# A change to a kernel

A Trainium2 kernel in raw Bass. Each change is traced through the code before it is run; then its result is given, and at the end why.

## The inputs

From the reference program:

~~~python
D_MODEL = 1024
BATCH = 1
SEQ = 512
DEPTH = 2
HEAD_DIM = 64
N_HEADS = 16
D_MIX = N_HEADS * HEAD_DIM
N_HEADS_A = 8
N_KV_A = 2
WINDOW = 128
N_HEADS_B = 4
MOBA_BLOCK = 256
MOBA_TOPK = 3
N_HEADS_C = 4
C_KV_LATENT = 128
N_IDX_HEADS = 4
IDX_DIM = 64
DSA_TOPK = 256
D_FF = 2816
N_BUCKETS = 32
MAX_DISTANCE = 128
RMS_EPS = 1e-6
Q_BLOCK = 128
A_Q = N_HEADS_A * HEAD_DIM
A_KV = N_KV_A * HEAD_DIM
B_QKV = N_HEADS_B * HEAD_DIM
C_Q = N_HEADS_C * HEAD_DIM
C_QIDX = N_IDX_HEADS * IDX_DIM
COL_SIZES = (A_Q, A_KV, A_KV, B_QKV, B_QKV, B_QKV, C_Q, C_KV_LATENT, C_QIDX, IDX_DIM, N_IDX_HEADS)
D_IN = A_Q + 2 * A_KV + 3 * B_QKV + C_Q + C_KV_LATENT + C_QIDX + IDX_DIM + N_IDX_HEADS
N_A_LAYERS = DEPTH // 2
N_B_LAYERS = DEPTH - N_A_LAYERS
A_HEADS = 8
A_HEAD_DIM = D_MODEL // A_HEADS // 2
B_HEADS = 16
B_HEAD_DIM = D_MODEL // B_HEADS
CONV_WIDTH = 3
SUBLN_EPS = 1e-5
NEG_INF = -1e30
_drawn_inputs = setup_inputs
def setup_inputs(seed=0):
    out = dict(first_inputs(seed))
    for name, value in second_inputs(seed + 1).items():
        if name != "x":
            out[name + "_2"] = value
    return out
def setup_inputs(seed=0):
    import zlib
    import numpy as np
    out = dict(_drawn_inputs(seed))
    spreads = {}
    factors = {'a_lam_q1_2': 3.794, 'a_lam_k1_2': 3.22, 'b_f_2': 25.896, 'b_norm_pre_2': 6.304}
    for name, (base, spread) in spreads.items():
        noise = np.random.default_rng([zlib.crc32(name.encode()), seed]).standard_normal(out[name].shape)
        drawn = base * np.exp(spread * noise) if base else spread * noise
        out[name] = __import__('jax').numpy.asarray(drawn.astype(out[name].dtype))
    for name, factor in factors.items():
        out[name] = (out[name] * factor).astype(out[name].dtype)
    return out
~~~

## The kernel

This version passes the check below. Parts that the changes do not touch are left out, as marked.

~~~python
import math
from contextlib import ExitStack
import numpy as np
import concourse.bass as bass
from concourse import mybir
T, D, F, P = 512, 1024, 2816, 128
DEPTH, HD = 2, 64
KT, NT = D // P, T // P
FB = F // P
HALVES = 2
FH = FB // HALVES
KH = KT // 2
BUCKETS, MAX_DIST, WINDOW = 32, 128, 128
D_IN, D_KVF = 2244, 2064
HA, HB, HC, HI = 8, 4, 4, 4
# ... lines 16 to 29 left out
MIX_Q = 10
KI_COLS = D_IN - W_IN_COLS[KI] * P
FG_ROW, FG_COLS = 96, 112
# ... lines 33 to 48 left out
NP = KT
# ... lines 50 to 52 left out
def pair_plan(stage, p):
    narrow = stage.startswith("mix") and p < HA // 2
    early = stage.startswith("mix") and p < (HA + HB) // 2
# ... lines 56 to 83 left out
def program(nc, A, out, stages):
# ... lines 85 to 87 left out
    UNIT, BASE = [], {}
# ... lines 89 to 97 left out
        BASE[name] = len(UNIT)
# ... lines 99 to 171 left out
    FF = {n: FB * i for i, n in enumerate(n for n in stages if n[:3] in ("ffn", "con"))}
    CV = {n: FB * i for i, n in enumerate(n for n in stages if n[:4] == "conv")}
    FAST = {n: i for i, n in enumerate(n for n in stages if kind(n) == "ffn")}
    FAST_FROM = [3, 0]
    PAIR, LOADED, fast_units = {}, {}, set()
    loaded = [0, 0]
    for n in FAST:
        for hf in range(HALVES):
            for j in range(FAST_FROM[hf], FH):
# ... lines 181 to 189 left out
    with ctx:
# ... lines 191 to 196 left out
        def put(name, shape, at=None, dt=f32):
            size = 4 * int(np.prod(shape[1:]))
            return nc.alloc_sbuf_tensor_at(name, shape, dt, offset=room(size) if at is None else at)
# ... lines 200 to 214 left out
        home = [[put(f"home_{part}{i}", [P, KT, P], bias_at + 4 * D * (2 * n + i), f32r) for i in range(2)]
                for n, part in enumerate(("hi", "lo"))]
# ... lines 217 to 363 left out
        acthi_ready, act_ready = sem("acthi_ready"), sem("act_ready")
# ... lines 365 to 399 left out
        def before_pair(name, hf, j):
            return (hf, j - 2) if j >= FAST_FROM[hf] + 2 else (0, FH - 1 - (j % 2)) if hf else None
# ... lines 402 to 411 left out
        def softmax_job(stage, n):
            if stage.startswith("mix"):
                lo = HD * (n % 2)
                q = proj[lo:lo + HD, QP + n // 2, :]
                if n < HA:
                    keys_of = proj[:, KA, :] if n // (HA // 2) == n % 2 else k_swap
                    return dict(q=q, k=keys_of[lo:lo + HD, :], window=True,
                                bias=lambda i: bias_win[:, n, NEAR - (P if i == 0 else NEAR):NEAR])
                h = n - HA
                k = proj[lo:lo + HD, KB + h // 2, :] if h < HB else k_sp[lo:lo + HD, :]
                return dict(q=q, k=k, window=False, bias=lambda i: bias_far[:, h, T - P * (i + 1):T])
            if stage == "diff":
                h, lo = n // 2, HD * (n % 2)
                return dict(q=proj[lo:lo + HD, h, :], k=proj[lo:lo + HD, KT + h, :], window=False,
                            bias=lambda i, h=h: bias_diff[:, h, T - P * (i + 1):T])
            lo = HD * (n % 2)
            return dict(q=proj[lo:lo + HD, 2 * KT + n // 2 % Q_RING, :], k=proj[lo:lo + HD, n // 2, :], window=False, decay=n,
# ... lines 429 to 453 left out
        gain_at, at = {}, 0
# ... lines 455 to 474 left out
        FOLLOW = {a: "diff" if b == "final" else b for a, b in NEXT.items() if b not in CHAINED}
        SQUARES = {n: acc for n in CHAINED}
        CONV_FF = {n: sum(FB for m in stages[:i] if kind(m) == "conv") for i, n in enumerate(stages)}
        def wait_x(eng, stage, k):
            if stage is None:
                eng.wait_ge(bank_free[k % 2], k // 2 + 1)
            elif stage in X_FIRST:
# ... lines 482 to 486 left out
        POOL_LOW = range(8, MIX_Q + NP + 2)
        ROUNDS = {4: 1, 5: 2, 6: 5, 7: 6, 8: 10, 9: 13, 10: 16}
        SLOT_ROUNDS = [19, 24, 29, 34, 41, 48]
        def lead(stage):
            return 3 if stage in MIX else 2
        block = ctx.enter_context(nc.Block())
        @block.sync
        def _(sp):
            def load(c, src, j=None):
                nk, cols = UNIT[c]
                if c >= 2:
                    sp.wait_ge(lo_ready, c - 1 if j is None else c - 1 + 2 * j)
                elif j is not None:
                    sp.wait_ge(lo_ready, c + 1 + 2 * (j - 1))
                sp.dma_start(raw[c % 2][:, 0:nk, 0:cols], src).then_inc(raw_full[c % 2], 16)
# ... lines 502 to 507 left out
            def kview(w, l):
                return w[l].rearrange("(k p) n -> p k n", p=P)
            def fast_gate(name, hf, j, w):
                p, prior, c = j % 2, before_pair(name, hf, j), BASE[name] + 30 * hf
                if prior is None:
                    if p == 1:
                        sp.wait_ge(lo_ready, c + 2 * FAST_FROM[0] - 1)
                    elif c:
# ... lines 516 to 518 left out
                elif hf and j == 1:
# ... lines 520 to 524 left out
            def fast_up(name, hf, j, w):
                p, prior, c = j % 2, before_pair(name, hf, j), BASE[name]
                if prior is not None:
                    sp.wait_ge(s_last, 2 * of_pair(name, *prior) + 1)
                    sp.wait_ge(lo_ready, c + 30 * prior[0] + 2 * prior[1] + 2)
                sp.dma_start(raw_up(name, j)[:, :, :],
                             w[:, :, (hf * FH + j) * P:(hf * FH + j + 1) * P]).then_inc(u_full[p], 16)
            def load_down(name, hf, n, down):
# ... lines 533 to 536 left out
                elif n == 1:
# ... lines 538 to 541 left out
            def copy_bias_row(n):
                r, h = divmod(n, 8)
                if n == 0:
                    sp.wait_ge(tab_one, 16 * 3)
                row = bass.AP(brow_one[r].ap().tensor, h * SPAN, [[0, P], [1, SPAN]])
# ... lines 547 to 556 stand in the diff
                        fast_up(name, 0, j, up)
                for n in range(KT):
                    load_down(name, 0, n, down)
                    if n == KT - 3:
                        fast_gate(name, 1, 0, gate)
                        fast_up(name, 1, 0, up)
                for j in range(1, FH):
                    fast_gate(name, 1, j, gate)
                    fast_up(name, 1, j, up)
# ... lines 566 to 570 left out
            def ff(name, up_a, up_b, down):
                for hf in range(HALVES):
                    c = BASE[name] + 30 * hf
                    first = hf * FH * P
                    with sp.Fori(1 if c == 0 else 0, FH) as j:
                        for s, w in enumerate((up_a, up_b)):
                            load(c + s, w[:, :, DS(first + P * j, P)], j)
                    c += 2 * FH
                    with sp.Fori(0, KT // 2) as j:
                        for s in range(2):
                            load(c + s, down[:, hf * FH:(hf + 1) * FH, DS(2 * P * j + P * s, P)], j)
            def columns(c, w, n):
                with sp.Fori(0, n // 2) as j:
                    for s in range(2):
                        load(c + s, w[:, :, DS(P * s + 2 * P * j, P)], j)
            sp.dma_start(xtok[:, :, :], A["x"][0].rearrange("(t p) d -> p t d", p=P)).then_inc(x_in, 16)
            load(0, kview(A["ffn1_w_gate"], 0)[:, :, 0:P])
            load(1, kview(A["ffn1_w_up"], 0)[:, :, 0:P])
            for n, g in enumerate(GAINS):
                rows = GAIN_ROWS.get(g, 1) * KT
                src = A[g].rearrange("l (k p) -> (l k) p", p=P) if len(A[g].shape) == 2 else \
                    A[g].rearrange("(k p) -> k p", p=P)
                sp.dma_start(gain_rows[gain_at[g, 0]:gain_at[g, 0] + rows, :], src).then_inc(gains_in, 16)
            sp.dma_start(few_rows[0:DEPTH, :], A["kv_norm_c"]).then_inc(rows_in, 16)
            sp.dma_start(few_rows[DEPTH:DEPTH + 1, :], A["a_subln_2"]).then_inc(rows_in, 16)
            for l in range(DEPTH):
                taps = A["ffn_conv_w_2"][l].rearrange("c (j p) -> (c j) p", p=P)
                sp.dma_start(conv_rows[2 * l][0:4 * FB, :], taps[0:4 * FB, :]).then_inc(rows_in, 16)
                sp.dma_start(conv_rows[2 * l + 1][0:2 * FB, :], taps[4 * FB:6 * FB, :]).then_inc(rows_in, 16)
                sp.dma_start(conv_rows[2 * l + 1][2 * FB:4 * FB, :],
                              A["ffn_conv_b_2"][l].rearrange("(j p) -> j p", p=P)).then_inc(rows_in, 16)
            load(2, kview(A["ffn1_w_gate"], 0)[:, :, P:2 * P])
            sp.wait_ge(consts, 1)
            sp.dma_start(table[2 * BUCKETS:3 * BUCKETS, 0:HA], A["rel_bias_table"][:, 0:HA]).then_inc(small_in, 16)
            sp.dma_start(table[0:BUCKETS, 8:16], A["rel_bias_table"][:, 8:16]).then_inc(small_in, 16)
            sp.dma_start(table[0:BUCKETS, 16:24], A["rel_bias_2"]).then_inc(small_in, 16)
            sp.dma_start(onehot[:, :], A["onehot"]).then_inc(small_in, 16)
            sp.dma_start(w_kvup[:, :, :], A["w_kv_up_c"].rearrange("l p n -> p l n")).then_inc(small_in, 16)
            sp.dma_start(sinks[:, :, :].rearrange("p l h -> p (l h)"),
# ... lines 610 to 615 stand in the diff
            for name in stages:
                l = int(name[-1]) if name[-1] in "01" else 0
                c = BASE[name]
                if kind(name) == "ffn":
                    w = name[:4]
                    fast_ff(name, kview(A[w + "_w_gate"], l), kview(A[w + "_w_up"], l), kview(A[w + "_w_down"], l))
                elif kind(name) == "mix":
                    w = kview(A["w_in"], l)
                    for i, b in enumerate(W_IN_ORDER):
                        cb = W_IN_COLS[b]
                        load(c + i, w[:, :, P * cb:P * cb + UNIT[c + i][1]])
                    columns(c + 18, kview(A["w_out"], l), KT)
                elif kind(name) == "diff":
                    w = kview(A["a_w_qkv_2"], 0)
# ... lines 630 to 632 left out
                    columns(c + 3 * KT, kview(A["a_w_o_2"], 0), KT)
                elif kind(name) == "fox":
                    w = A["w_kvf_2"].rearrange("(k p) n -> p k n", p=P)
                    load(c, w[:, :, D_KVF - FG_COLS:D_KVF])
                    columns(c + 1, w, KT)
                    values(c + 1 + KT, w[:, :, D:2 * D])
                    columns(c + 1 + 2 * KT, kview(A["b_w_q_2"], 0), KT)
                    columns(c + 1 + 3 * KT, kview(A["b_w_o_2"], 0), KT)
                elif kind(name) == "conv":
                    w = kview(A["ffn_w_in_2"], l)
                    ff(name, w[:, :, 0:F], w[:, :, F:2 * F], kview(A["ffn_w_out_2"], l))
# ... lines 644 to 648 left out
        def _(pool):
# ... lines 650 to 691 left out
            def weight_sums(name, hf, j):
                p, n = j % 2, of_pair(name, hf, j)
                up = [raw_up(name, j)[:, KH * i:KH * (i + 1), :].rearrange("p k f -> p (k f)") for i in range(2)]
                if j == FAST_FROM[hf]:
# ... lines 696 to 700 left out
                nc.gpsimd.tensor_tensor(s_two[:, 1, :], up[0], up[1], ALU.add).then_inc(s_made, 1)
# ... lines 702 to 705 left out
            def fast_ff(name):
                token_sums(name)
                for hf in range(HALVES):
# ... lines 709 to 711 left out
                    for j in range(FAST_FROM[hf], FH):
                        if j == FAST_FROM[hf]:
# ... lines 714 to 721 left out
            def sub_diagonal(u):
                pool.wait_ge(sub_inv, sub_set(u) + 1)
                if u >= 2:
                    pool.wait_ge(sub_spread, u - 1)
                nc.gpsimd.tensor_tensor(sub_diag_at(u).rearrange("p (t q) -> p t q", t=NT),
                                        ident[:, :].unsqueeze(1).broadcast_to([P, NT, P]),
                                        sub_var[:, u, :].unsqueeze(2).broadcast_to([P, NT, P]),
                                        ALU.mult).then_inc(sub_diag, 1)
            def pair_scale(stage, p):
                plan = PLAN[stage, p]
                for u, ph in enumerate(plan["used"]):
                    if ph not in plan["pool"]:
                        continue
                    pool.wait_ge(recip_ready, INVERTED[stage, p] + u + 1)
                    for x in range(2):
                        n = 2 * p + x
                        g, job = JOB[stage] + n, softmax_job(stage, n)
                        for i, _ in plan["phases"][ph]:
                            if i in plan["pool_tiles"]:
                                tile = ring_of(stage)[n % 4][:, plan["at"][i]:plan["at"][i] + keys(job, i)[1]]
                                ins = nc.gpsimd.tensor_scalar(tile, tile, recip[:, g % 4, i:i + 1], None, ALU.mult)
                        ins.then_inc(pn_ready, 1)
            def low(c):
                pool.wait_ge(lo_ready, c)
                pool.wait_ge(hi_ready, c + 1)
                nc.gpsimd.tensor_tensor(w_lo[c % 2][:, 0:KT, :], raw[c % 2][:, 0:KT, :],
                                        w_hi[c % 2][:, 0:KT, :].bitcast(f32), ALU.subtract).then_inc(lo_ready, 1)
            before = None
            for name in stages:
# ... lines 751 to 754 left out
                if name in MIX:
# ... lines 756 to 762 left out
                    for j, t in enumerate(T_ORDER):
                        if j == 2:
                            low(BASE[name] + POOL_LOW[0])
# ... lines 766 to 768 left out
                                                pattern=[[-1, P]], channel_multiplier=1).then_inc(score_masked, 1)
                        if MIX[name] == 0 and j < 2:
                            spread_bias(bias_far, 1, T, slice(2 * j + 4, 2 * j + 6), c + 7 + j)
                    for i in range(POOL_LOW[0] + 1, MIX_Q + lead(name)):
                        low(BASE[name] + i)
                    for p in range(NP):
                        if MIX_Q + p + lead(name) in POOL_LOW:
                            low(BASE[name] + MIX_Q + p + lead(name))
                        pair_scale(name, p)
                if name == "diff":
                    pool.wait_ge(tab_dram, 16 * 8 * 3)
                    if MIX:
                        pool.wait_ge(s_biased, NT * JOB[name])
                    for j in range(4):
                        spread_bias(bias_diff, 2, T, slice(2 * j, 2 * j + 2), BASE[name] + 5 + 2 * j)
                    c = BASE[name] + 2 * KT
                    for i in range(2, KT + 2):
                        low(c + i)
# ... lines 787 to 790 left out
                if name == "fox":
# ... lines 792 to 817 left out
                    for p in range(NP):
                        pair_scale(name, p)
# ... lines 820 to 833 left out
        def _(act):
            def hi(c, j=0, also=None, freed=None):
                if c >= len(UNIT):
                    return
                nk, cols = UNIT[c]
                if also is not None:
                    act.wait_ge(*also)
                if freed is not None:
                    act.wait_ge(*freed)
                elif c >= 2 and c not in THIRD and c not in HOMES:
                    act.wait_ge(mm_done, c - (3 if c - 2 in HOMES else 1) + 2 * j)
                act.wait_ge(raw_full[c % 2], 16 * RAW_N[c] + 16 * j)
                nc.scalar.activation(split_home(c)[0][:, 0:nk, 0:cols], raw[c % 2][:, 0:nk, 0:cols],
                                     ACT.Copy).then_inc(hi_ready, 1)
            def third_high(stage, c):
                act.wait_ge(pt_turned, TURNED[stage, NP - 2] + len(PLAN[stage, NP - 2]["steps"]))
                hi(c)
# ... lines 851 to 887 left out
            def part_copy(event, half):
                act.wait_ge(part_done, PARTS[event, half] + 1)
                tok = slice(0, T) if half is None else HALF[half]
# ... lines 891 to 904 left out
            def finish(name):
# ... lines 906 to 908 left out
                hi(c)
                hi(c + 1)
# ... lines 911 to 914 left out
                if following is None:
# ... lines 916 to 918 left out
                for half in range(2):
                    for k in range(KT):
# ... lines 921 to 923 left out
                        if half == 0 and k == 4:
                            half_root("post_" + name, 1)
                        if half == 1 and k == 1:
                            part_copy(following, 0)
                        if half == 1 and k == 4:
                            half_root(following, 0)
                        if half == 1 and k == 5:
                            hi(c + 2)
                spread_copy(following, 0)
            def act_high(jj):
                nc.scalar.activation(act_hi[:, DS(jj, 1), :], prod[:, :].rearrange("p (o n) -> p o n", o=1),
                                     ACT.Copy).then_inc(acthi_ready, 1)
            def down_parts(c, name, halves=False, last=False):
                if c + 2 in THIRD:
                    hi(c + 3)
                with act.Fori(1 if c + 2 in THIRD else 0, KT // 2 - 1) as j:
                    hi(*((c + 4, j - 1) if c + 2 in THIRD else (c + 2, j)))
                    hi(c + 3, j)
                if halves or last:
                    return
                hi(c + KT)
                follow = FOLLOW.get(name)
                if follow:
                    for k in range(KT - 1):
                        h_high(follow, k)
                hi(c + KT + 1)
                if follow:
# ... lines 951 to 957 stand in the diff
            def token_high(name, n):
                act.wait_ge(t_made, 4 * FAST[name] + n + 1)
                if n == 3:
                    act.wait_ge(mm_done, BASE[name] + 2 * FAST_FROM[0])
                dst = t_hi[:, n, :, :] if n < 3 else h_hi[:, 0:KH, HALF[1]]
                nc.scalar.activation(dst, t_raw[:, n, :, :], ACT.Copy).then_inc(thi_ready, 1)
            def gated_ff(name):
                a0 = FF[name]
                def silu(hf, j):
                    c = BASE[name] + 30 * hf
                    act.wait_ge(bank_free[0], XT_USES + c // 2 + 1 + j)
                    nc.scalar.activation(gated[:, :], gate_sum[j % 2][:, :], ACT.Silu).then_inc(silu_ready, 1)
                def product_high(hf, j):
                    c = BASE[name] + 30 * hf
                    act.wait_ge(bank_free[1], XT_USES + (c + 1) // 2 + 1 + j)
                    act_high(j)
                def raw_high(hf, j):
                    c, p = BASE[name] + 30 * hf, j % 2
                    if j == FAST_FROM[hf]:
                        act.wait_ge(mm_done, c + (2 * FAST_FROM[0] if hf == 0 else 0) - 1)
# ... lines 978 to 988 left out
                def sums_high(hf, j, second):
# ... lines 990 to 994 left out
                    if j == FAST_FROM[hf]:
                        act.wait_ge(lo_ready, c + (2 * FAST_FROM[0] if hf == 0 else 0))
# ... lines 997 to 1003 left out
                for hf in range(HALVES):
                    c = BASE[name] + 30 * hf
                    j0, down = FAST_FROM[hf], c + 2 * FH
                    if hf == 0:
                        early = name == stages[0]
                        silu(0, 0)
                        if early:
                            token_high(name, 0)
# ... lines 1012 to 1026 stand in the diff
                    sums_high(hf, j0, False)
                    if hf == 0:
                        part_of(0, j0, "P1", gate_sum[j0 % 2][:, HALF[0]], SUM_D[j0 % 2])
                        sums_high(0, j0, True)
                        product_high(0, 2)
                    for j in range(j0, FH):
                        more = j + 1 < FH
                        if j > j0:
                            silu(hf, j - 1)
# ... lines 1036 to 1042 left out
                        if j > j0:
                            product_high(hf, j - 1)
                        elif hf == 0:
                            token_high(name, 3)
                        if not more:
                            hi(down, freed=(prod_done, product_count(name, hf, j, "P6")))
# ... lines 1049 to 1051 left out
                    silu(hf, FH - 1)
                    hi(down + 1, freed=(mm_done, down))
                    product_high(hf, FH - 1)
# ... lines 1055 to 1057 left out
            def conv_ff(name):
                l = int(name[-1])
                def tap(dst, src, ch):
                    nc.scalar.activation(dst[:, :], src[:, :], ACT.Identity, bias=conv[:, l, 3, DS(ch, 1)],
                                         scale=conv[:, l, 2, DS(ch, 1)]).then_inc(tap_ready, 1)
# ... lines 1063 to 1069 stand in the diff
                            act.wait_ge(prod_ready, cv + j)
# ... lines 1071 to 1080 stand in the diff
                        if early and first:
                            hi(at + 4)
                        if early:
                            act.wait_ge(*made_v)
                        else:
                            hi(at + 3, jj, also=made_v)
# ... lines 1087 to 1089 left out
                        if early and first:
                            hi(at + 5)
                    for j in range(lead):
                        pair(j, first=(j == 0))
                    with act.Fori(lead, FH - 1) as j:
# ... lines 1095 to 1144 left out
            def pair_slots(stage, q0):
                for p in range(-1, NP):
# ... lines 1147 to 1149 left out
                    for part in range(3):
# ... lines 1151 to 1154 left out
                        if part == 0 and p + 1 + lead(stage) <= NP + 1:
                            hi(q0 + p + 1 + lead(stage))
# ... lines 1157 to 1171 left out
            def head_slots(q0):
                for v in range(-1, KT):
                    if v >= 1:
                        head_out(v - 1)
                    for part in range(3):
# ... lines 1177 to 1180 left out
                        if part == 0 and v + 3 <= KT + 1:
                            hi(q0 + v + 3)
# ... lines 1183 to 1193 left out
            for k in range(0, KT, 2):
                act.wait_ge(x_turned, k + 1)
                nc.scalar.activation(xres[:, k, :], bank[0][:, :], ACT.Copy).then_inc(bank_free[0], 1)
                if k == 2:
                    hi(0)
# ... lines 1199 to 1203 left out
            hi(1)
            def token_root():
                act.wait_ge(x_in, 16)
                for t in range(NT):
                    if t == 2:
                        hi(2)
# ... lines 1210 to 1230 left out
            for name in stages:
# ... lines 1232 to 1238 left out
                if name not in HALVED and name != stages[0]:
                    hi(c + 2)
                if name == stages[0]:
                    hi(c + 4)
                    token_spread()
                elif name in HALVED:
                    part_copy(name, 1)
                    hi(c + 3)
                    half_root(name, 1)
                    spread_copy(name, 1)
                else:
                    root("final" if name == "diff" else name, D)
                    hi(c + 3)
# ... lines 1252 to 1258 left out
                elif kind(name) == "mix":
                    l = MIX[name]
                    values = [v_win[:, :, :], v_blk[:, :, 0:P], v_blk[:, :, P:2 * P], v_sp[:, :, :]]
                    for i, cb in enumerate(W_IN_ORDER[0:MIX_Q + 1]):
                        if i >= 2:
                            hi(c + i + 2)
# ... lines 1265 to 1292 left out
                    pair_slots(name, c + MIX_Q)
                    down_parts(c + MIX_Q + NP, name)
                elif kind(name) == "diff":
                    for i in range(2, 2 * KT):
                        if i == KT + 3:
                            take_values(name, 0)
                        hi(c + i + 2)
# ... lines 1300 to 1304 left out
                elif kind(name) == "fox":
                    z, e, u, cq, ck = (t[FG_ROW:FG_ROW + 16, :] for t in fgate)
                    for i in range(1 + 2 * KT):
                        if i == KT + 4:
                            take_values(name, 0)
                        if i >= 2:
                            hi(c + i + 2)
# ... lines 1312 to 1330 left out
                elif kind(name) == "conv":
# ... lines 1332 to 1340 left out
        def _(dve):
# ... lines 1342 to 1348 left out
            def lo(c, j=0):
                if c >= len(UNIT):
                    return
                nk, cols = UNIT[c]
                dve.wait_ge(hi_ready, c + 1 + 2 * j)
                w_high, w_low = split_home(c)
                nc.vector.tensor_tensor(w_low[:, 0:nk, 0:cols], raw[c % 2][:, 0:nk, 0:cols],
                                        w_high[:, 0:nk, 0:cols].bitcast(f32), ALU.subtract).then_inc(lo_ready, 1)
            def third_low(c):
                dve.wait_ge(lo_ready, c)
                lo(c)
# ... lines 1360 to 1373 left out
            def h_low(name, k):
                dve.wait_ge(hhi_ready, KT * PRE[name] + k + 1)
                nc.vector.scalar_tensor_tensor(h_lo[:, k, :], xres[:, k, :], pre_gain(name, k), h_hi[:, k, :].bitcast(f32),
                                               ALU.mult, ALU.subtract).then_inc(h_ready, 1)
# ... lines 1378 to 1410 left out
            def post(name, how):
# ... lines 1412 to 1414 left out
                lo(c)
                half_take(name, how, 0, 1)
                lo(c + 1)
# ... lines 1418 to 1420 left out
                for half, tok in enumerate(HALF):
                    for k in range(KT + lag):
# ... lines 1423 to 1426 left out
                        if k < KT:
                            if k >= 4 and half == 0:
                                dve.wait_ge(x_first, T_FIRST[name] + k - 3)
                            elif k >= 4:
# ... lines 1431 to 1443 left out
                if name in NEXT:
                    lo(c + 2)
# ... lines 1446 to 1451 left out
            def act_low(count, jj):
                dve.wait_ge(acthi_ready, count)
                nc.vector.tensor_tensor(act_lo[:, DS(jj, 1), :], prod[:, :].rearrange("p (o n) -> p o n", o=1),
                                        act_hi[:, DS(jj, 1), :].bitcast(f32), ALU.subtract).then_inc(act_ready, 1)
            def output_gemm(c, how, name, halves=False, fast=None, taken=0):
                def take(c, n, j=0):
# ... lines 1458 to 1465 left out
                    elif how == "half":
                        ins = nc.vector.scalar_tensor_tensor(xres[:, DS(n, 1), :], got, 0.5, xres[:, DS(n, 1), :],
                                                             ALU.mult, ALU.add)
                    elif how == "add":
                        ins = nc.vector.tensor_tensor(xres[:, DS(n, 1), :], got, xres[:, DS(n, 1), :], ALU.add)
                    elif how == "set":
# ... lines 1472 to 1475 left out
                if c + 2 in THIRD:
                    take(c, 0)
                    take(c + 1, 1)
                    lo(c + 3)
                with dve.Fori(1 if c + 2 in THIRD else 0, KT // 2 - 1) as j:
                    for s in range(2):
                        take(c + s, 2 * j + s, j)
                        lo(*((c + 4, j - 1) if c + 2 + s in THIRD else (c + 2 + s, j)))
                if halves:
                    return
                follow = FOLLOW.get(name)
                take(c + KT - 2, KT - 2)
                if fast:
                    raw_low(fast, 1, 0)
                    sums_low(fast, 1, 0, False)
                    take(c + KT - 1, KT - 1)
                    return
                lo(c + KT)
                if follow:
                    for k in range(KT - 1):
                        h_low(follow, k)
                take(c + KT - 1, KT - 1)
                if follow:
                    h_low(follow, KT - 1)
                lo(c + KT + 1)
            def token_low(name, n):
                dve.wait_ge(thi_ready, 4 * FAST[name] + n + 1)
                low, high = (t_lo[:, n, :, :], t_hi[:, n, :, :]) if n < 3 else \
                    (h_lo[:, 0:KH, HALF[1]], h_hi[:, 0:KH, HALF[1]])
                nc.vector.tensor_tensor(low, t_raw[:, n, :, :], high.bitcast(f32), ALU.subtract).then_inc(tlo_ready, 1)
# ... lines 1506 to 1515 left out
            def last_sums(name, hf, j):
                p, n, c = j % 2, of_pair(name, hf, j), BASE[name] + 30 * hf
                gate, up = ([t[:, KH * i:KH * (i + 1), :].rearrange("p k f -> p (k f)") for i in range(2)]
                            for t in (raw_g[p], raw_up(name, j)))
                if j == FAST_FROM[hf]:
                    dve.wait_ge(mm_done, c + (2 * FAST_FROM[0] if hf == 0 else 0))
# ... lines 1522 to 1524 left out
                nc.vector.tensor_tensor(ws_raw[:, 4, 1, :], gate[0], up[0], ALU.subtract).then_inc(s_last, 1)
                nc.vector.tensor_tensor(ws_raw[:, 5, 1, :], gate[1], s_two[:, 0, :], ALU.subtract).then_inc(s_last, 1)
            def gated_ff(name):
# ... lines 1528 to 1544 left out
                def up_cross(hf, j):
                    dve.wait_ge(prod_done, product_count(name, hf, j, "P7"))
                    dve.wait_ge(part_copied, 3 * of_pair(name, hf, j) + 3)
                    dve.wait_ge(act_ready, FF[name] + FH * hf + j)
                    nc.vector.tensor_tensor(prod[:, HALF[1]], SUM_D[j % 2], gate_sum[(j + 1) % 2][:, HALF[1]],
                                            ALU.add).then_inc(cross_sum, 1)
                def product_last(hf, j):
                    dve.wait_ge(silu_ready, FF[name] + FH * hf - CONV_FF[name] + 1 + j)
# ... lines 1553 to 1558 left out
                def gate_whole(j):
                    divided(BASE[name] + 2 * j, gate_sum[j % 2][:, :])
                def product_whole(j):
# ... lines 1562 to 1567 stand in the diff
                    a0, j0, down = FF[name] + FH * hf, FAST_FROM[hf], c + 2 * FH
                    if hf == 0:
                        early = name == stages[0]
# ... lines 1571 to 1588 stand in the diff
                        raw_low(name, 0, j0)
                        sums_low(name, 0, j0, False)
                        last_sums(name, 0, j0)
                        product_whole(2)
                        gate_first(0, j0)
                        sums_low(name, 0, j0, True)
                        act_low(a0 + 3, 2)
                    for j in range(j0, FH):
# ... lines 1597 to 1610 left out
                        if j > j0:
                            act_low(a0 + j, j - 1)
                        elif hf == 0:
                            token_low(name, 3)
                        last_low(hf, j)
                        if not more:
                            lo(down)
# ... lines 1618 to 1623 left out
                    lo(down + 1)
                    act_low(a0 + FH, FH - 1)
# ... lines 1626 to 1629 left out
            def conv_ff(name):
                l = int(name[-1])
                for hf in range(HALVES):
                    c = BASE[name] + 30 * hf
                    a0, cv = FF[name] + FH * hf, CV[name] + FH * hf
                    def taps(dst, src, ch, count):
                        dve.wait_ge(tap_ready, count)
                        nc.vector.scalar_tensor_tensor(dst[:, 1:T], src[:, 0:T - 1], conv[:, l, 1, DS(ch, 1)],
                                                       dst[:, 1:T], ALU.mult, ALU.add).then_inc(conv_step, 1)
# ... lines 1639 to 1652 stand in the diff
                        if not first:
                            act_low(a0 + j, j - 1)
                        taps(tap_g, scaled_g, hf * FH + j, 2 * cv + 1 + 2 * j)
                        if early and first:
                            lo(at + 4)
                        divided(at + 1, scaled_v[:, :], jj)
                        if not early:
                            lo(at + 3, jj)
                        taps(tap_v, scaled_v, FB + hf * FH + j, 2 * cv + 2 + 2 * j)
                        dve.wait_ge(conv_done, 2 * cv + 2 + 2 * j)
                        if not first:
                            dve.wait_ge(act_ready, a0 + j)
                        dve.wait_ge(gelu_ready, cv + 1 + j)
                        nc.vector.tensor_tensor(prod[:, :], gated[:, :], tap_v[:, :], ALU.mult).then_inc(prod_ready, 1)
                    for j in range(lead):
                        pair(j, first=(j == 0))
                    with dve.Fori(lead, FH - 1) as j:
                        pair(j)
                    pair(FH - 1)
                    act_low(a0 + FH, FH - 1)
# ... lines 1673 to 1750 left out
                                tile = ring_of(stage)[n % 4][:, plan["at"][i]:plan["at"][i] + keys(softmax_job(stage, n), i)[1]]
# ... lines 1752 to 1767 left out
            def pair_slots(stage, q0, rounds):
                for p in range(-1, NP):
# ... lines 1770 to 1776 left out
                    if p + 3 <= NP + 1 and stage not in MIX:
                        lo(q0 + p + 3)
# ... lines 1779 to 1858 left out
            for k in range(1, KT, 2):
                dve.wait_ge(x_turned, k + 1)
                nc.vector.tensor_copy(xres[:, k, :], bank[1][:, :]).then_inc(bank_free[1], 1)
                if k == 3:
                    lo(0)
            for k in range(KT):
                h_low(stages[0], k)
            lo(1)
# ... lines 1867 to 1885 left out
            for name in stages:
# ... lines 1887 to 1889 left out
                if name not in HALVED:
                    lo(c + 2)
                if name == stages[0]:
                    token_diag()
                if name == stages[0]:
                    lo(c + 3)
                    dve.wait_ge(rstd_ready, 1)
                elif name in HALVED:
                    lo(c + 3)
                    half_diag(name, 1)
                    dve.wait_ge(rstd_ready, ROOT[name] + 1)
                else:
                    invert("final" if name == "diff" else name)
                    lo(c + 3)
# ... lines 1904 to 1907 left out
                elif kind(name) == "mix":
# ... lines 1909 to 1918 left out
                    for i, cb in enumerate(W_IN_ORDER[0:MIX_Q + 2]):
# ... lines 1920 to 1928 left out
                        if i >= 2 and c + i + 2 < c + POOL_LOW[0]:
                            lo(c + i + 2)
# ... lines 1931 to 1936 left out
                    pair_slots(name, c + MIX_Q, slot_rounds)
                    output_gemm(c + MIX_Q + NP, "add", name)
                elif kind(name) == "diff":
                    make_lambda()
                    for i in range(2 * KT + 1):
# ... lines 1942 to 1945 left out
                        if 2 <= i < 2 * KT:
                            lo(c + i + 2)
# ... lines 1948 to 1951 left out
                elif kind(name) == "fox":
                    z, e, u, cq, ck = (t[FG_ROW:FG_ROW + 16, :] for t in fgate)
                    for i in range(1 + 2 * KT):
# ... lines 1955 to 1957 left out
                        elif i <= KT:
# ... lines 1959 to 1961 left out
                        if i >= 2:
                            lo(c + i + 2)
# ... lines 1964 to 1979 left out
                        if i == 11:
                            high, low, minus_high, minus_low = (t[FG_ROW:FG_ROW + 16, :] for t in fparts)
                            chain(nc.vector.tensor_copy(high, cq))
                            chain(nc.vector.tensor_tensor(low, cq, high.bitcast(f32), ALU.subtract))
                            chain(nc.vector.tensor_scalar(minus_high, high.bitcast(f32), -1.0, None, ALU.mult))
                            nc.vector.tensor_scalar(minus_low, low.bitcast(f32), -1.0, None, ALU.mult).then_inc(fg_ready, 1)
                        if i >= KT + 5:
                            h_low("fox_q", 2 * (i - KT - 5))
                            h_low("fox_q", 2 * (i - KT - 5) + 1)
# ... lines 1989 to 1991 left out
                elif kind(name) == "conv":
# ... lines 1993 to 1996 left out
        def _(pe):
            def gemm(c, x_hi, x_lo, ready, count, j=0, midway=None):
# ... lines 1999 to 2004 left out
                for k in range(nk):
                    if midway is not None and k == 2:
# ... lines 2007 to 2042 left out
            def fast_pairs(name, hf):
# ... lines 2044 to 2060 left out
                for j in range(FAST_FROM[hf], FH):
                    n, d, first = of_pair(name, hf, j), SUM_D[j % 2], j == FAST_FROM[hf]
# ... lines 2063 to 2086 left out
                down, a0 = c + 2 * FH, FF[name] + FH * hf
# ... lines 2088 to 2090 left out
            def down_blocks(c, blocks, count, freed=None):
# ... lines 2092 to 2094 left out
                for k in blocks:
                    pe.wait_ge(act_ready, count + k + 1)
# ... lines 2097 to 2493 left out
            for name in stages:
# ... lines 2495 to 2498 left out
                if name in FAST:
# ... lines 2500 to 2502 left out
                    for hf in range(HALVES):
                        down, a0 = c + 30 * hf + 2 * FH, FF[name] + FH * hf
# ... lines 2505 to 2525 left out
                elif kind(name) == "mix":
# ... lines 2527 to 2564 left out
                    wait_evacuated(pe, c + MIX_Q - 1)
# ... lines 2566 to 2633 left out
~~~

## The check

Each version is built for the chip and then run in the instruction-level simulator with its race detector on. The run must end, and the outputs must be finite and agree with the reference within bounds. A version can fail by a data race, a semaphore race, a deadlock, NaN or inf, wrong values, a read of memory that it has not written, or a refusal by the build. The simulator fills memory that was never written with NaN and refuses most reads of bytes that still belong to an earlier tile. The race detector takes semaphore waits and drains, with what follows from them, as order. Queue order serves between TensorE's matmuls and transposes, except in the row-tile case below; on another engine it does not order a compute instruction's write after an earlier compute instruction's read, whatever the distance. It also counts as data races, when nothing orders them, two engines on one PSUM bank and 32-partition quadrant, reads included; two matmuls from different row tiles of one tiling mode into one bank and quadrant; and two Pool instructions in which different Q7 cores both read or both write the same 16 partitions, the cores being counted from each operand's start partition. A wait on an engine's compute instruction covers its earlier compute instructions. Most reads of SBUF or PSUM bytes last written under another tensor's name are refused, padding included.

## Change 1, to the kernel above

~~~diff
--- before.py
+++ after.py
@@ -547,10 +547,8 @@
                 sp.dma_start(brow_d[r].ap()[h], row).then_inc(tab_dram, 16)
             def fast_ff(name, gate, up, down):
                 c = BASE[name]
-                for u in range(3 if c == 0 else 0, 2 * FAST_FROM[0]):
+                for u in range(4 if c == 0 else 0, 2 * FAST_FROM[0]):
                     load(c + u, (gate, up)[u % 2][:, :, P * (u // 2):P * (u // 2 + 1)])
-                    if c == 0 and u == 3:
-                        fast_up(name, 0, FAST_FROM[0], up)
                 for j in range(FAST_FROM[0], FH):
                     fast_gate(name, 0, j, gate)
                     if c or j > FAST_FROM[0]:
@@ -610,6 +608,8 @@
                           A["attn_sinks"].rearrange("l h -> (l h)").partition_broadcast(P)).then_inc(small_in, 16)
             sp.dma_start(bf_col[FG_ROW:FG_ROW + 16, :],
                           A["b_f_2"].rearrange("(h a) -> h a", a=1)).then_inc(small_in, 16)
+            load(3, kview(A["ffn1_w_up"], 0)[:, :, P:2 * P])
+            fast_up(stages[0], 0, FAST_FROM[0], kview(A["ffn1_w_up"], 0))
             for n, w in enumerate(("a_lam_q1_2", "a_lam_k1_2", "a_lam_q2_2", "a_lam_k2_2")):
                 sp.dma_start(lam_in[:, n, :],
                               A[w].rearrange("l d -> (l d)").partition_broadcast(P)).then_inc(small_in, 16)
@@ -951,7 +951,7 @@
                     h_high(follow, KT - 1)
             def full_input(name):
                 for k in range(KT):
-                    if name == stages[0] and k == 2:
+                    if name == stages[0] and k == 0:
                         hi(3)
                     nc.scalar.activation(h_full[:, k, :], xres[:, k, :], ACT.Copy,
                                          scale=pre_gain(name, k)).then_inc(full_ready, 1)
@@ -1012,15 +1012,12 @@
                         else:
                             hi(c + 4)
                         product_high(0, 0)
+                        silu(0, 1)
+                        hi(c + 5)
+                        product_high(0, 1)
                         if early:
                             token_high(name, 1)
-                            hi(c + 5)
-                        silu(0, 1)
-                        if early:
                             token_high(name, 2)
-                        else:
-                            hi(c + 5)
-                        product_high(0, 1)
                     raw_high(hf, j0)
                     if hf == 0:
                         silu(0, 2)
@@ -1063,7 +1060,7 @@
                 for hf in range(HALVES):
                     c = BASE[name] + 30 * hf
                     cv = CV[name] + FH * hf
-                    lead = 2 if hf == 0 else 1
+                    lead = 3 if hf == 0 else 1
                     def pair(j, first=False):
                         at, jj = (c + 2 * j, 0) if isinstance(j, int) else (c + 2 * lead, j - lead)
                         if not first:
@@ -1071,10 +1068,9 @@
                         made_g = (bank_free[c % 2], XT_USES + c // 2 + 1 + j)
                         made_v = (bank_free[(c + 1) % 2], XT_USES + (c + 1) // 2 + 1 + j)
                         early = at in FIRST
-                        if early:
-                            act.wait_ge(*made_g)
-                        else:
-                            hi(at + 2, jj, also=made_g)
+                        if not early:
+                            hi(at + 2, jj)
+                        act.wait_ge(*made_g)
                         if not first:
                             act_high(j - 1)
                         tap(tap_g, scaled_g, hf * FH + j)
@@ -1562,6 +1558,8 @@
                     c = BASE[name] + 2 * j
                     dve.wait_ge(silu_ready, FF[name] - CONV_FF[name] + 1 + j)
                     dve.wait_ge(mm_done, c + 2)
+                    if j:
+                        dve.wait_ge(act_ready, FF[name] + j)
                     nc.vector.tensor_tensor(prod[:, :], gated[:, :], result(c + 1)[:, :], ALU.mult).then_inc(bank_free[1], 1)
                 for hf in range(HALVES):
                     c = BASE[name] + 30 * hf
@@ -1571,18 +1569,19 @@
                         gate_whole(0)
                         if early:
                             lo(c + 4)
+                            gate_whole(1)
                         product_whole(0)
                         if not early:
                             lo(c + 4)
                         act_low(a0 + 1, 0)
-                        gate_whole(1)
+                        if not early:
+                            gate_whole(1)
+                            token_low(name, 0)
+                        product_whole(1)
+                        lo(c + 5)
+                        act_low(a0 + 2, 1)
                         if early:
-                            lo(c + 5)
-                        token_low(name, 0)
-                        product_whole(1)
-                        if not early:
-                            lo(c + 5)
-                        act_low(a0 + 2, 1)
+                            token_low(name, 0)
                         token_low(name, 1)
                         gate_whole(2)
                         token_low(name, 2)
@@ -1639,14 +1638,17 @@
                         dve.wait_ge(conv_step, count)
                         nc.vector.scalar_tensor_tensor(dst[:, 2:T], src[:, 0:T - 2], conv[:, l, 0, DS(ch, 1)],
                                                        dst[:, 2:T], ALU.mult, ALU.add).then_inc(conv_done, 1)
-                    lead = 2 if hf == 0 else 1
+                    lead = 3 if hf == 0 else 1
                     def pair(j, first=False):
                         at, jj = (c + 2 * j, 0) if isinstance(j, int) else (c + 2 * lead, j - lead)
                         early = at in FIRST
                         if not first:
                             dve.wait_ge(prod_ready, cv + j)
+                        sooner = hf == 0 and isinstance(j, int) and j == 2
+                        if sooner:
+                            lo(at + 2, jj)
                         divided(at, scaled_g[:, :], jj)
-                        if not early:
+                        if not early and not sooner:
                             lo(at + 2, jj)
                         elif not first:
                             lo(at + 3)
~~~

### Trace

1. The hunks, in order.
- `fast_ff` on sync: for `c == 0`, `load(3)` and the first `fast_up` leave the loop, which now starts at `u = 4`.
- Sync prologue: `load(3, ...)` and `fast_up(stages[0], 0, 3, ...)` now stand before the four `lam_in` DMAs. This touches `raw[1]`, `raw_full[1]`, `raw_up`, `u_full[1]` and `small_in` timing.
- ACT `full_input`: `hi(3)` moves from k = 2 to k = 0 (`hi_ready`, `full_ready`).
- ACT `gated_ff`: in the early stage `silu(0, 1)`, `hi(c + 5)`, `product_high(0, 1)` now precede `token_high` 1 and 2.
- ACT `conv_ff`: `lead` for hf 0 goes from 2 to 3, and `hi(at + 2, jj)` no longer waits `made_g`, which is waited for after it.
- DVE `product_whole`: a new wait on `act_ready` for j > 0.
- DVE `gated_ff`: early order changes (`gate_whole(1)` before `product_whole(0)`, `lo(c + 5)` after `product_whole(1)`, `token_low` 0 later).
- DVE `conv_ff`: `lead` 3, a `sooner` flag for j == 2, and a changed condition on `lo(at + 2)`.

2. Sync loads. `load(3)` waits `lo_ready >= 2`, as it did before. `fast_up` with hf = 0, j = 3 has `before_pair` = None (3 >= 5 is false and hf is 0), so it has no wait of its own, but it still follows the `load(3)` wait in sync's program. The sequence stays load 3, fast_up, load 4, load 5. Only the `lam_in` DMAs change sides. Could `lo_ready` 2 depend on `lam_in`? `lo(1)` follows `h_low` for eight k, which need `hhi_ready` and gains. The printed chain has no `small_in` wait. Who waits on the full `small_in` count is left out. No fault shows in the printed lines.

3. `hi(3)` at k = 0. It waits `raw_full[1]`, filled by `load(3)` after `lo(1)`. The printed part of the DVE path to `lo(1)` is the `xres` copies, `lo(0)`, `h_low` and `lo(1)`; none needs `full_ready` 1 or 2. The call site of `full_input` is left out. The printed dependencies form no cycle.

4. Early `gated_ff`, traced with c = 0.
- DVE: gate 0, lo 4, gate 1, product 0, act_low 0, product 1, lo 5, act_low 1, token_low 0 and 1, gate 2, token_low 2.
- ACT: silu 0, token_high 0, product_high 0, silu 1, hi 5, product_high 1, token_high 1 and 2.
- Gate 1 needs unit 2 and `lo(2)`, issued earlier. It does not need product 0.
- Product 0 needs silu 0, and silu 0 needs gate 0. Silu 1 needs gate 1, already issued.
- Product 1 needs silu 1 and unit 3.
- `lo(5)` needs `hi(5)`, and `hi(5)` waits at most `mm_done` 4, that is unit 3. No cycle appears.

5. Does `product_whole(1)` overwrite `prod` or race on `gated`? Formerly the order after `act_low(0)` came through gate 1 and silu 1. Gate 1 now precedes `act_low(0)`, so that chain is lost, and the queue does not order a write after an earlier read. The added `dve.wait_ge(act_ready, FF[name] + j)` supplies it: `act_low(a0 + 1, 0)` raises `act_ready` to FF + 1, the value waited for with j = 1. `act_low` itself waits `acthi_ready`, which covers ACT's read of `prod`. For j = 2 the count FF + 2 comes from `act_low(a0 + 2, 1)`, issued earlier. `gated` is rewritten by silu 1 after `product_high(0, 0)` has waited for product 0's `bank_free[1]`. This closes.

6. Token pieces. `token_low` n waits for `token_high` n. `token_high` 1 comes after `product_high(0, 1)`, which needs product 1, issued before `token_low` 1. The non-early order of both engines comes out as before: gate 1, token_low 0, product 1, lo 5, act_low 1. Closed.

7. Conv on ACT, hf = 0. Pairs 0 and 1 have `at` = c and c+2. The first early pair does `hi(c + 4)` and `hi(c + 5)`. Pair 2 is now unrolled with at = c+4, jj = 0. Is c+4 in `FIRST`? Its definition is left out, but in the old code, with lead 2, the `Fori` used at = c+4. Had that been early, the loop would never have issued any `hi(c + 6, jj)` or `hi(c + 7, jj)`. So it is not early. ACT pair 2 therefore issues `hi(c + 6)` (waiting `mm_done` c+5), waits `made_g`, does `act_high(1)` and `tap`, then `hi(c + 7, 0, also=made_v)`. The loop from 3 has at = c+6 and continues with `hi(c + 8, j - 3)`; its `mm_done` and `raw_full` counts agree.

8. Conv on DVE, pair 2: `sooner` = True, `early` = False, `first` = False. `lo(c + 6)` runs first and waits `hi_ready` c+7. ACT's `hi(c + 6)` no longer waits `made_g`, so this step goes through. Then `divided(c + 4)` runs. Next stands
`if not early and not sooner: lo(at + 2, jj)` / `elif not first: lo(at + 3)`.
The first condition is False because of `sooner`. The `elif` was meant for the early pair 1 (`lo(c + 5)`), but here `not first` is True, so `lo(c + 7)` is issued at this point.

9. Can that `lo(c + 7)` finish? It waits `hi_ready >= c + 8`, the count after `hi(c + 7)`. On ACT that is `hi(at + 3, jj, also=made_v)`, where `made_v` is `bank_free[(c + 1) % 2] >= XT_USES + (c + 1) // 2 + 1 + 2`. That increment belongs to the evacuation of unit c+5, `divided(at + 1, scaled_v[:, :], jj)`, which stands later in the same DVE pair. DVE waits for ACT's `hi(c + 7)`, and ACT waits for DVE's `divided(c + 5)`. In this conv stage `hi` is issued once per unit, in unit order, so no other instruction can raise `hi_ready` to c+8. The cycle holds on every schedule.

10. Even without the cycle, `if not early: lo(at + 3, jj)` would run `lo(c + 7)` a second time and put `lo_ready` one ahead. That lies behind the block. In hf = 1 `sooner` is False, and pairs 0 and 1 of hf = 0 keep their branches. The earlier `hi(at + 2)` still keeps its `mm_done` and `raw_full` waits, so its weight buffer is protected.

11. The early feed-forward reordering closes on its counts, and the lost `prod` order is restored by the new `act_ready` wait. What remains is pair 2 of the first conv stage, where the `elif` sends DVE into `lo(c + 7)` ahead of the evacuation ACT needs. The forecast is a hang there, certain on any schedule, with no earlier fault in the printed lines.

Verdict before the run: it deadlocks (chance of passing: 3 in 100).

### Result

The version deadlocked.

~~~text
DeadlockException: Deadlock detected!
simulate(): machine quiescent with 14 timeline(s) still parked — deadlock:
  Core 0: DVE waits for ACT, ACT waits for DVE.
  The program has branches, so an instruction said to be still to come may never run.
  Core 0: DVE is stuck at I-12682 (TensorTensor, kernel.py:1351): hi_ready (Sem102) is 331 and must be >= 332. ACT I-6476 (Activation, kernel.py:846) would add 1, but comes 1 instruction after I-6475, where ACT is stuck; 71 more instructions would add to it.
  Core 0: ACT is stuck at I-6475
~~~

## Trying a fix

Steps 8 and 9 found this. DVE at kernel.py:1351 wants `hi_ready` 332 and has 331, which fits `lo(c + 7)` if c is 324. ACT I-6476 would raise it, behind I-6475, likely the `made_v` wait. The `elif` must hold for early pairs only.

~~~diff
--- before.py
+++ after.py
@@ -1651,5 +1651,5 @@
                         if not early and not sooner:
                             lo(at + 2, jj)
-                        elif not first:
+                        elif early and not first:
                             lo(at + 3)
                         if not first:
~~~

Pair 2 now runs `lo(c + 6)`, `divided(c + 4)`, `divided(c + 5)` and one `lo(c + 7)`, so ACT's `made_v` arrives and `lo_ready` is not raised twice. Early pair 1 still runs `lo(c + 5)`. `hi(c + 6)` keeps its `mm_done` wait, which guards the weight buffers. What remains is a fault the hang hid: an order that rested on the old `made_g` wait, or a left-out count that still assumes a lead of 2. Neither shows in the printed lines. Chance of passing: 87 in 100.

The patched version passed the check.

The pass confirms that keeping pair 2 out of the `elif` removes the hang. In the simulator it exposed no second fault in the other hunks, which no run tested alone; the patched version was not run on a chip. The patch cures the fault and adds no wait. It gives up nothing of the change: `lead = 3` and the sooner `lo(c + 6)` both stay. That `hi(c + 6)` waits on `mm_done` rests on the left-out `THIRD` and `HOMES`. The report does not name the wait at I-6475; that it is `made_v`, raised by `divided(c + 5)`, is read from the code, and the body of `divided` is left out.

## Why change 1 failed

The rule that decides the case follows from the code: a wait never ends if it stands, on its own engine, in front of an instruction without which its count cannot be reached. Before the change, `elif not first` stood behind `if not early` alone, so only an early pair could reach it. The semaphores are real, so a chip would hang too (not run). The Trainium skill's page on debugging hangs lists unsatisfiable semaphore waits as a cause.

The trace in hindsight. Steps 8 and 9 decided it, and both hold. Steps 2 and 3 leaned on left-out lines, the `small_in` waiters and the call of `full_input`, and step 3 did not test the `mm_done` wait that `hi(3)` makes unless unit 3 is in `THIRD` or `HOMES`, whose definitions are left out. The patched version passed with those early-stage edits in it, which settles them for the simulator. Step 7 inferred from the old loop that c+4 is not in `FIRST`, which fits the message and the pass. The doubled `lo(c + 7)` of step 10 has the same source, and the same one-line patch removes it.

To carry over. When a new flag is added to an `if` condition, run every case through the `elif` behind it, since a case excluded from the first branch may enter one written for another. In unrolled pairs, check that each cross-engine wait stands after the evacuation its producer needs.
